# A change to a kernel

A Trainium2 kernel in raw Bass. Each change is traced through the code before it is run; then its result is given, and at the end why.

## The inputs

From the reference program:

~~~python
D_MODEL = 1024
BATCH = 1
SEQ = 512
DEPTH = 2
GRID_W = 64
CTX_LEN = 256
HEAD_DIM = 64
BRANCH_WIDTH = D_MODEL // 2
N_BRANCH = 4
NA_HEADS = BRANCH_WIDTH // HEAD_DIM
NA_KR = 8
NA_KC = 16
SW_HEADS = BRANCH_WIDTH // HEAD_DIM
SW_KV_HEADS = 2
SW_WINDOW = 128
SW_BLOCK = 128
GLA_HEADS = 4
GLA_DK = BRANCH_WIDTH // 2
GLA_DV = BRANCH_WIDTH
GLA_RANK = 16
GLA_TAU = 16.0
GLA_CHUNK = 64
HY_WIDTH = BRANCH_WIDTH
HY_CONV = 3
HY_EMB = 33
HY_FFN = 64
HY_TARGET = 1e-2
HY_FAST_PCT = 0.3
HY_SLOW_PCT = 1.5
ROPE_BASE = 10000.0
EPS = 1e-6
NEG_INF = -1e30
F32 = jnp.float32
IN_WIDTHS = (
    BRANCH_WIDTH, BRANCH_WIDTH, BRANCH_WIDTH, BRANCH_WIDTH,
    BRANCH_WIDTH, SW_KV_HEADS * HEAD_DIM, SW_KV_HEADS * HEAD_DIM, BRANCH_WIDTH,
    GLA_DK, GLA_DK, GLA_DV, GLA_RANK, GLA_RANK, BRANCH_WIDTH,
    3 * HY_WIDTH, BRANCH_WIDTH,
    N_BRANCH * D_MODEL,
)
IN_TOTAL = sum(IN_WIDTHS)
kernel_name = "hybrid_dit_parallel_mixers"
_drawn_inputs = setup_inputs
def setup_inputs(seed: int = 0) -> dict:
    key = jax.random.key(seed)
    ks = jax.random.split(key, 28)
    nrm = lambda k, shape, scale: jax.random.normal(k, shape, jnp.float32) * scale
    d = D_MODEL
    return {
        "x": nrm(ks[0], (BATCH, SEQ, d), 1.0),
        "c": nrm(ks[1], (BATCH, d), 1.0),
        "ctx": nrm(ks[2], (BATCH, CTX_LEN, d), 1.0),
        "c_ctx": nrm(ks[3], (d,), 1.0),
        "norm_w": 1.0 + nrm(ks[4], (DEPTH, d), 0.02),
        "w_mod": nrm(ks[5], (DEPTH, d, 3 * d), d ** -0.5),
        "b_mod": nrm(ks[6], (DEPTH, 3 * d), 0.01),
        "w_in": nrm(ks[7], (DEPTH, d, IN_TOTAL), d ** -0.5),
        "rpb": nrm(ks[8], (DEPTH, NA_HEADS, 2 * NA_KR - 1, 2 * NA_KC - 1), 0.5),
        "sink": nrm(ks[9], (DEPTH, SW_HEADS), 0.5),
        "w_alpha_up": nrm(ks[10], (DEPTH, 2, GLA_RANK, GLA_DK), GLA_RANK ** -0.5),
        "b_alpha": nrm(ks[11], (DEPTH, 2, GLA_DK), 0.1),
        "gla_norm_w": 1.0 + nrm(ks[12], (DEPTH, GLA_DV // GLA_HEADS), 0.02),
        "conv_w": nrm(ks[13], (DEPTH, HY_CONV, 3 * HY_WIDTH), HY_CONV ** -0.5),
        "conv_b": nrm(ks[14], (DEPTH, 3 * HY_WIDTH), 0.01),
        "filt_w1": nrm(ks[15], (DEPTH, HY_EMB, HY_FFN), HY_EMB ** -0.5),
        "filt_b1": nrm(ks[16], (DEPTH, HY_FFN), 0.1),
        "filt_w2": nrm(ks[17], (DEPTH, HY_FFN, HY_FFN), HY_FFN ** -0.5),
        "filt_b2": nrm(ks[18], (DEPTH, HY_FFN), 0.1),
        "filt_w3": nrm(ks[19], (DEPTH, HY_FFN, HY_FFN), HY_FFN ** -0.5),
        "filt_b3": nrm(ks[20], (DEPTH, HY_FFN), 0.1),
        "filt_freq": 1.0 + nrm(ks[21], (DEPTH, HY_FFN), 0.02),
        "filt_wout": nrm(ks[22], (DEPTH, HY_FFN, 2 * HY_WIDTH), HY_FFN ** -0.5),
        "filt_bias": nrm(ks[23], (DEPTH, HY_WIDTH), 0.5),
        "w_branch": nrm(ks[24], (DEPTH, N_BRANCH, BRANCH_WIDTH, d), BRANCH_WIDTH ** -0.5),
        "w_out": nrm(ks[25], (DEPTH, d, d), d ** -0.5),
        "final_norm_w": 1.0 + nrm(ks[26], (d,), 0.02),
    }
def setup_inputs(seed=0):
    import zlib
    import numpy as np
    out = dict(_drawn_inputs(seed))
    spreads = {}
    factors = {'b_mod': 2.842,
     'sink': 8.0,
     'b_alpha': 2.767,
     'gla_norm_w': 7.987,
     'conv_b': 22.799,
     'filt_freq': 8.0,
     'final_norm_w': 8.388,
     'rpb': 5.449}
    for name, (base, spread) in spreads.items():
        noise = np.random.default_rng([zlib.crc32(name.encode()), seed]).standard_normal(out[name].shape)
        drawn = base * np.exp(spread * noise) if base else spread * noise
        out[name] = __import__('jax').numpy.asarray(drawn.astype(out[name].dtype))
    for name, factor in factors.items():
        out[name] = (out[name] * factor).astype(out[name].dtype)
    return out
~~~

## The kernel

This version passes the check below. Parts that the changes do not touch are left out, as marked.

~~~python
import math
from contextlib import ExitStack
import numpy as np
import concourse.bass as bass
from concourse import mybir
F32 = mybir.dt.float32
F32R = mybir.dt.float32r
BF16 = mybir.dt.bfloat16
I32 = mybir.dt.int32
ALU = mybir.AluOpType
ACT = mybir.ActivationFunctionType
AX = mybir.AxisListType.X
D_MODEL, SEQ, CTX, DEPTH = 1024, 512, 256, 2
T = SEQ + CTX
KT = D_MODEL // 128
# ... lines 16 to 19 left out
EPS = 1e-6
# ... lines 21 to 30 left out
TILES = {
    "D": [("u", i, UH + 128 * i, False) for i in range(12)] + [("gd", i, GH + 128 * i, False) for i in range(4)],
    "C": [("lr", 0, LRF, True)] + [("kg", i, KG + 128 * i, True) for i in range(2)]
         + [("qg", i, QG + 128 * i, False) for i in range(2)] + [("vg", i, VG + 128 * i, True) for i in range(4)]
         + [("gg", i, GG + 128 * i, False) for i in range(4)],
    "A": [("ka", i, KA + 128 * i, True) for i in range(4)] + [("va", i, VA + 128 * i, True) for i in range(4)]
# ... lines 37 to 40 left out
MIXERS = ("D", "C", "A", "B")
BRANCH = {"A": 0, "B": 1, "C": 2, "D": 3}
# ... lines 43 to 60 stand in the diff
        order += [("proj", L, "out", m) for m in range(KT)]
    return order
ORDER = tile_order()
POS = {key: n for n, key in enumerate(ORDER)}
SPLITS = [key for key in ORDER if key[0] in ("proj", "gate")]
# ... lines 66 to 71 left out
X_AT = 13312
# ... lines 73 to 79 stand in the diff
NSQ, NRS = 19456, 25600
MACC, MGATE, MPROD = 19456, 25600, (12288, 27136)
FZE, FH0, FH1, FT, FABS = KSPEC, KSPEC + 512, KSPEC + 1024, KSPEC + 1536, KSPEC + 2048
FHF, FHB, FDEC = ZSPEC, ZSPEC + 2048, HV
# ... lines 84 to 92 stand in the diff
          bias, rope, rot, alpha_w, masks_f, masks_b, masks_u, x_mid, v_mid, out):
    with ExitStack() as ctx:
        def sb(name, shape, dt=F32):
            return ctx.enter_context(nc.sbuf_tensor(name, shape, dt))
        def sem(name):
            return ctx.enter_context(nc.semaphore(name))
# ... lines 99 to 105 left out
        ones, ident = const_f[:, 0:128], const_f[:, 128:256]
        ident_b = sb("ident_b", [128, 128], BF16)
        bmask = sb("bmask", [128, 2, 128], BF16)
        cmask = sb("cmask", [128, 2, T], BF16)
        umask = sb("umask", [128, 2, 128], I32)
        alt = const_f[:, 256:257]
        rotm = sb("rotm", [128, 128])
        aw = sb("aw", [32, 512])
# ... lines 114 to 119 stand in the diff
        gend = sb("gend", [128, 2, 12])
        pf = ctx.enter_context(nc.psum_tensor("psum", [128, 8 * 512], F32))
        def at(off, *shape):
            n = int(np.prod(shape))
            v = ar[:, off:off + n]
            if len(shape) == 1:
                return v
            names = "abcd"[:len(shape)]
            return v.rearrange(f"p ({' '.join(names)}) -> p {' '.join(names)}",
                               **{k: s for k, s in zip(names, shape)})
        y = {b: at(Y_AT[b], 4, T) for b in MIXERS}
        slot_tile = ring[:, :, :].rearrange("p s (k m) -> p s k m", k=KT)
        slot_br = ring[:, :, :].rearrange("p s (b k m) -> p s b k m", b=2, k=4)
        ring_full = [sem(f"ring_full{s}") for s in range(SLOTS)]
        ring_read = [sem(f"ring_read{s}") for s in range(SLOTS)]
# ... lines 135 to 137 left out
        first_in = sem("first_in")
# ... lines 139 to 144 stand in the diff
        h_ready = sem("h_ready")
        v_tr = sem("v_tr")
        v_done = sem("v_done")
# ... lines 148 to 150 left out
        aw_in = sem("aw_in")
        x_in = sem("x_in")
        x_saved = sem("x_saved")
# ... lines 154 to 163 left out
        norm_ps = sem("norm_ps")
        norm_ms = sem("norm_ms")
# ... lines 166 to 174 left out
        hy_out = sem("hy_out")
        gl_alpha = sem("gl_alpha")
        gl_z = sem("gl_z")
        gl_ln = sem("gl_ln")
# ... lines 179 to 184 stand in the diff
        gl_kv = sem("gl_kv")
        gl_state = sem("gl_state")
        gl_qk = sem("gl_qk")
        gl_at = sem("gl_at")
        gl_atc = sem("gl_atc")
# ... lines 190 to 195 stand in the diff
        vblk_in = sem("vblk_in")
# ... lines 197 to 220 left out
        def slot(key):
            return POS[key] % SLOTS
        def turns(key):
            return POS[key] // SLOTS + 1
        def wait_used(eng, key):
            if key[0] == "gate":
                eng.wait_ge(mg_unit, MG(key[1]) + 4 * key[2] + key[3] + 1)
            else:
                eng.wait_ge(tile_ready, tile_no[key[1:]] + 1)
        def next_split(key, ahead=2):
            n = SPLIT_NO[key] + ahead
# ... lines 232 to 238 stand in the diff
            return (t % 2) * 1024
        def wait_tile(eng, L, name, i):
            t = tile_no[L, name, i]
            eng.wait_ge(drained[t % 2], t // 2 + 1)
# ... lines 243 to 269 left out
        for L in range(DEPTH):
# ... lines 271 to 275 left out
        hy_runs = [(0, False), (0, True), (1, False)]
# ... lines 277 to 381 left out
        def _(pe):
# ... lines 383 to 396 stand in the diff
                return pe.matmul(out, w_lo[:, w, k, :], h_hi[:, k, src], start=False, stop=last)
            def transpose_values(L, mixer, what, i):
                n = value_no(L, what, i)
                wait_tile(pe, L, what, i)
                if n:
                    pe.wait_ge(v_done, n)
                v = at(VT_AT[mixer] + T * (n % 2), T)
                for tt in range(6):
# ... lines 405 to 411 stand in the diff
                    key = ("proj", L, what, i)
                    t = tile_no[L, what, i]
                    pe.wait_ge(ring_read[slot(key)], turns(key))
                    if t >= 2:
                        pe.wait_ge(drained[t % 2], t // 2)
                    for c0, c1 in ((0, SEQ), (SEQ, width(L, need))):
                        if c1 == c0:
                            continue
                        for k in range(KT):
                            if n == 0 and mixer == "D" and c0 == 0:
                                pe.wait_ge(h_ready, 2 * KT * L + k + 1)
                            mm = split_product(pf[:, pair(t) + c0:pair(t) + c1], SPLIT_NO[key] % 2, slice(c0, c1), k,
# ... lines 424 to 441 stand in the diff
                h3, wo = at(FH0, 512)[0:64, :], at(FWO, 1024)[0:64, :]
                if step < 3:
# ... lines 444 to 490 left out
            def hyena(run):
# ... lines 492 to 521 left out
                for cc in range(4):
                    if cc >= 2:
                        pe.wait_ge(hy_out, 4 * run + cc - 1)
                    for j in range(2 * nt):
# ... lines 526 to 558 stand in the diff
                        base = 2048 if d == 0 else 0
# ... lines 560 to 568 left out
                    for e in range(2):
                        rows = slice(64 * e, 64 * e + 64)
                        for d in range(2):
                            pe.wait_ge(gl_state, 2 * N + e + 1)
                            pe.wait_ge(gl_qk, 2 * N + d + 1)
                            base = (2048 if e == 0 else 0) + 1024 * d
                            for tt in range(nto):
                                mm = pe.matmul(pf[:, base + 128 * tt:base + 128 * tt + 128],
                                               E[rows, d, 1, 128 * tt:128 * tt + 128], E[rows, d, 0, 128 * tt:128 * tt + 128],
                                               start=True, stop=True)
# ... lines 579 to 585 stand in the diff
                        for tt in range(nto):
                            o = pf[:, base + 128 * tt:base + 128 * tt + 128]
                            pe.matmul(o, v[:, tt, vc], A[:, e, 0, 128 * tt:128 * tt + 128], start=True, stop=False)
                            pe.matmul(o, v[:, tt, vc], A[:, e, 1, 128 * tt:128 * tt + 128], start=False, stop=False)
                            for p in range(2):
                                for d in range(2):
                                    mm = pe.matmul(o[:, 64 * p:64 * p + 64], S[rows, d, state_slot(d, 2 * tt + p), :],
# ... lines 593 to 606 stand in the diff
# ... lines 607 to 751 left out
            for step in range(filter_steps(4)):
                filter_step(HYN[False], 0, step)
                mod_tile(*MOD_AT["start"][step], "start")
            barrier(pe, PH(0, "filter"))
# ... lines 756 to 761 stand in the diff
# ... lines 762 to 780 left out
        def _(act):
# ... lines 782 to 791 left out
            def drain(L, mixer):
                for n, (what, i, _, need) in enumerate(TILES[mixer]):
# ... lines 794 to 820 left out
                    else:
                        off = {"ka": AK, "qb": BQ, "kb": BK, "qg": GQ, "kg": GK}[what]
                        drain_tile(L, what, i, need, at(off + T * i, T)[:, 0:w], ACT.Copy,
# ... lines 824 to 829 stand in the diff
                if step < 3:
                    act.wait_ge(filt_dve, bd + step + 1)
# ... lines 832 to 852 left out
            def hyena(run):
# ... lines 854 to 862 left out
                for j in range(2 * c["nt"]):
# ... lines 864 to 901 stand in the diff
                u0 = unit0[L, mixer]
                p_at = AP_ if A else BTMP
# ... lines 904 to 967 left out
            for L in range(DEPTH):
# ... lines 969 to 974 left out
                barrier(act, PH(L, "D"))
                if L < DEPTH - 1:
                    for step in range(filter_steps(2)):
                        filter_step(HYN[True], 1, step)
                    hyena(2 * L + 1)
# ... lines 980 to 986 stand in the diff
                attention(L, "B")
                merge(L)
            for k in range(KT):
                wait_tile(act, DEPTH - 1, "out", k)
                act.activation(at(NSQ, KT, T)[:, k, 0:SEQ], at(X_AT, KT, T)[:, k, 0:SEQ], ACT.Square).then_inc(fin_sq, 1)
            act.wait_ge(norm_ms, DEPTH + 1)
            act.activation(at(MGATE, SEQ), at(MGATE, SEQ), ACT.Sqrt).then_inc(norm_rt, 1)
        @block.vector
        def _(dve):
            chain = [0]
            def link(ins):
                chain[0] += 1
                ins.then_inc(dve_chain, 1)
                dve.wait_ge(dve_chain, chain[0])
            def filter_step(c, run, step):
# ... lines 1002 to 1035 left out
                else:
# ... lines 1037 to 1045 left out
                    if j == 2 * nt - 1:
                        dve.wait_ge(filt_pe, bp + 3 + 6 * nt + 1)
                        dve.wait_ge(filt_dve, FD(run) + 3 + 4 * nt + 3)
                        dve.tensor_tensor(ks[0:1, nt, :], pf[0:1, 2048:2560], rl[0:1, :], ALU.mult).then_inc(filt_dve, 1)
            def low_part(n):
                key = SPLITS[n]
# ... lines 1052 to 1099 stand in the diff
                dst = (at(HX0, 4, T), at(HZ, 4, T), at(HV, 4, T))[i // 4][:, i % 4, :]
                src = pf[:, pair(t):pair(t) + T]
                dve.wait_ge(conv_ready, 12 * L + i + 1)
                for c0, c1 in segs:
                    ins = dve.scalar_tensor_tensor(dst[:, c0 + 1:c1], src[:, c0:c1 - 1], par[:, P_CW + i:P_CW + i + 1],
# ... lines 1105 to 1110 left out
            def project(L, mixer):
# ... lines 1112 to 1119 left out
                for j, (what, i, _, _) in enumerate(tiles):
# ... lines 1121 to 1123 left out
                    if what == "gd":
# ... lines 1125 to 1129 left out
                        dve.tensor_tensor(z, z, at(HV, 4, T)[:, i, 0:w], ALU.mult).then_inc(hy_z, 1)
                    if j >= 2 and tiles[j - 2][0] in VALUES:
# ... lines 1132 to 1137 stand in the diff
                        add_bias(0, 2 * KT, MOD_TILES)
            def hyena(run):
# ... lines 1140 to 1161 left out
                for cc in range(4):
                    dve.wait_ge(hy_inv, 4 * run + cc + 1)
                    zz, xx, yy = z[:, cc, c0:c0 + n], x0[:, cc, c0:c0 + n], y["D"][:, cc, c0:c0 + n]
                    dve.scalar_tensor_tensor(zz, zz, par[:, P_FB + cc:P_FB + cc + 1],
                                             pf[:, 512 * (4 + cc % 2):512 * (4 + cc % 2) + n], ALU.mult, ALU.add)\
                        .then_inc(hy_out, 1)
# ... lines 1168 to 1211 stand in the diff
                        for s in range(11):
                            n = chunk_at(d, s)
                            kv = pf[:, base + 1024 * (n % 2) + 128 * (n // 2):base + 1024 * (n % 2) + 128 * (n // 2) + 128]
                            ins = dve.scalar_tensor_tensor(S[:, d, s + 1, :], S[:, d, s, :], gend[:, d, n:n + 1], kv,
# ... lines 1216 to 1219 left out
                    for e in range(2):
                        for d in range(2):
                            dve.wait_ge(gl_at, 4 * N + 2 * e + d + 1)
                            base = (2048 if e == 0 else 0) + 1024 * d
# ... lines 1224 to 1241 stand in the diff
                dve.wait_ge(rope_in, 16 * (L + 1))
# ... lines 1243 to 1321 left out
            def merge(L):
# ... lines 1323 to 1350 left out
                for m in range(KT):
# ... lines 1352 to 1355 left out
                    for c, (c0, c1) in enumerate(((0, SEQ), (SEQ, w))):
                        if c1 > c0:
                            ins = dve.scalar_tensor_tensor(x[:, m, c0:c1], pf[:, pair(t) + c0:pair(t) + c1],
# ... lines 1359 to 1361 left out
                dve.memset(rmx[:, 2 + i:3 + i], 0.0).then_inc(mg_prod, 1)
# ... lines 1363 to 1368 stand in the diff
                    dve.wait_ge(par_in, 16 * L)
# ... lines 1370 to 1397 left out
    def tile(w, c0, n=128):
# ... lines 1399 to 1402 left out
    def weights(kind, L, a, b=None):
# ... lines 1404 to 1412 left out
        c0 = start[a, b]
# ... lines 1414 to 1432 left out
    for col, name in ((P_FREQ, "filt_freq"), (P_B1, "filt_b1"), (P_B2, "filt_b2"), (P_B3, "filt_b3")):
# ... lines 1434 to 1442 left out
    for j, c0 in enumerate(NATTEN_COL0):
        col, kcol = NKC * j + c, c0 + ck
        first = np.clip(col - NKC // 2, 0, GRID_W - NKC)
# ... lines 1446 to 1486 left out
    tt = np.arange(T)
# ... lines 1488 to 1533 left out
~~~

## The check

Each version is built for the chip and then run in the instruction-level simulator with its race detector on. The run must end, and the outputs must be finite and agree with the reference within bounds. A version can fail by a data race, a semaphore race, a deadlock, NaN or inf, wrong values, a read of memory that it has not written, or a refusal by the build. The simulator fills memory that was never written with NaN and refuses most reads of bytes that still belong to an earlier tile.

## Change 1, to the kernel above

~~~diff
--- before.py
+++ after.py
@@ -43,18 +43,24 @@
 MOD_TILES = 3 * KT
 BRANCH_TILES = 6
 MOD_AT = {"start": [(0, m) for m in range(2 * KT)],
-          "D": [(0, m) for m in range(2 * KT, MOD_TILES)] + [(1, m) for m in range(8)],
+          "norm": [(0, m) for m in range(2 * KT, 2 * KT + 5)],
+          "D": [(0, m) for m in range(2 * KT + 5, MOD_TILES)] + [(1, m) for m in range(8)],
           "C": [(1, m) for m in range(8, 21)],
           "A": [(1, m) for m in range(21, MOD_TILES)]}
+MOD_PLACES = ("start", "norm", "D", "C", "A")
+MOD_NO = {lm: n for n, lm in enumerate(lm for p in MOD_PLACES for lm in MOD_AT[p])}
+def riders(L, place, i):
+    if L or place not in MOD_AT:
+        return []
+    first = 2 if place == "A" else 0
+    return MOD_AT[place][i - first:i - first + 1] if i >= first else []
 def tile_order():
-    order = [("mod",) + lm for lm in MOD_AT["start"]]
+    order = [("mod",) + lm for lm in MOD_AT["start"] + MOD_AT["norm"]]
     for L in range(DEPTH):
         for b in MIXERS:
-            extra = MOD_AT.get(b, []) if L == 0 else []
             for i, ti in enumerate(TILES[b]):
                 order.append(("proj", L) + ti[:2])
-                if i < len(extra):
-                    order.append(("mod",) + extra[i])
+                order += [("mod",) + lm for lm in riders(L, b, i)]
         for m in range(KT):
             order += [("gate", L, m, 0), ("gate", L, m, 1), ("branch", L, m, 0),
                       ("gate", L, m, 2), ("gate", L, m, 3), ("branch", L, m, 1)]
@@ -73,7 +79,7 @@
 HX0, HZ, HV = 13312, 16384, 19456
 ZSPEC, HTMP = 22528, 26624
 LR, GQ, GK, GV, GE, GS, GL, GAT = 6144, 6912, 8448, 9984, 13056, 17664, 20736, 23808
-GR, GO = GL + 1536, (GL + 2304, 26880)
+GSQ, GO = (LR, GQ), (GK, 26880)
 AQ, AK, AV, AVB, ABIAS, AP_, APT, AO = 9216, 12288, 15360, (15360, 16384, 18432, 19456), 20480, 24576, 25856, 27136
 BQ, BK, BV, BROPE, BTMP = 12288, 15360, 16128, 16896, 17920
 VT_AT = {"C": GL, "A": AP_, "B": BTMP + 3072}
@@ -84,9 +90,10 @@
 FW, FWO = KSPEC + 3072, HTMP
 P_NORM, P_BMOD, P_CW, P_CB, P_FB, P_BA, P_GN, P_FREQ, P_B1, P_B2, P_B3, P_SINK, P_FIN, P_C, P_W = (
     0, 8, 32, 68, 80, 84, 88, 89, 90, 91, 92, 93, 101, 109, 125)
-MOD_COL = {"start": 3 * 512, "D": 7 * 512, "C": 7 * 512, "A": 7 * 512}
+MOD_COL = {"start": 3 * 512, "norm": 2 * 512, "D": 7 * 512, "C": 7 * 512, "A": 7 * 512}
 NORM_COL = 4 * 512
 VALUES = ("va", "vb", "vg")
+ALPHA_AT = {2: (0, 0), 3: (0, 1), 10: (1, 0), 11: (1, 1)}
 def gate_place(v):
     return BRANCH_TILES * (v // 4) + (0, 1, 3, 4)[v % 4]
 def build(nc, wstream, xT, params, zembT, filt_w, filt_wout, decay, dft, dft_c, idft, idft_c,
@@ -114,6 +121,7 @@
         par = sb("par", [128, P_W])
         csil = sb("csil", [128, 8, 2])
         mod = sb("mod", [128, DEPTH, MOD_TILES, 2])
+        mod_row = sb("mod_row", [2, 2, 128])
         nscale = sb("nscale", [128, 8, 2])
         stat = sb("stat", [128, 2, 4, 8])
         rmx = sb("rmx", [128, 4])
@@ -139,6 +147,8 @@
         par_first = sem("par_first")
         par_in = sem("par_in")
         csil_ready = sem("csil_ready")
+        row_done = sem("row_done")
+        mod_tr = sem("mod_tr")
         mod_done = sem("mod_done")
         norm_t = sem("norm_t")
         h_high = sem("h_high")
@@ -179,6 +189,7 @@
         gl_cum = sem("gl_cum")
         gl_rest = sem("gl_rest")
         gl_exp = sem("gl_exp")
+        gl_exp2 = sem("gl_exp2")
         gl_ke = sem("gl_ke")
         gl_tr = sem("gl_tr")
         gl_ket = sem("gl_ket")
@@ -190,6 +201,7 @@
         gl_o = sem("gl_o")
         gl_sq = sem("gl_sq")
         gl_ss = sem("gl_ss")
+        gl_rd = sem("gl_rd")
         gl_ms = sem("gl_ms")
         gl_rt = sem("gl_rt")
         gl_fin = sem("gl_fin")
@@ -232,7 +244,6 @@
             return n if n < len(SPLITS) else None
         def value_no(L, what, i):
             return 9 * L + {"vg": 0, "va": 4, "vb": 8}[what] + i
-        mod_places = [p for p in ("start",) + MIXERS if p in MOD_AT]
         def width(L, needed):
             return T if L < DEPTH - 1 or needed else SEQ
         def pair(t):
@@ -383,14 +394,24 @@
             def mod_tile(L, m, place):
                 key = ("mod", L, m)
                 j = MOD_AT[place].index((L, m))
-                if j == 0 and place != "start":
-                    pe.wait_ge(mod_done, mod_places.index(place))
+                if j == 0 and MOD_PLACES.index(place) >= 2:
+                    pe.wait_ge(mod_done, MOD_PLACES.index(place))
+                if j >= 2:
+                    pe.wait_ge(row_done, MOD_NO[L, m] - 1)
                 pe.wait_ge(ring_full[slot(key)], 16 * turns(key))
-                col = MOD_COL[place] + 2 * j
+                col = MOD_COL[place] + 128 * (j % 2)
                 for k in range(KT):
-                    mm = pe.matmul(pf[:, col:col + 2], slot_tile[:, slot(key), k, :], csil[:, k, :],
+                    mm = pe.matmul(pf[0:2, col:col + 128], csil[:, k, :], slot_tile[:, slot(key), k, :],
                                    start=(k == 0), stop=(k == KT - 1))
                 mm.then_inc(ring_read[slot(key)], 1)
+                if j:
+                    mod_column(place, j - 1)
+                if j == len(MOD_AT[place]) - 1:
+                    mod_column(place, j)
+            def mod_column(place, j):
+                pe.wait_ge(row_done, MOD_NO[MOD_AT[place][j]] + 1)
+                col = MOD_COL[place] + 256 + 2 * j
+                pe.matmul(pf[:, col:col + 2], mod_row[:, j % 2, :], ident[0:2, 0:2], start=True, stop=True).then_inc(mod_tr, 1)
             def split_product(out, w, src, k, first, last):
                 pe.matmul(out, w_hi[:, w, k, :], h_hi[:, k, src], start=first, stop=False)
                 pe.matmul(out, w_hi[:, w, k, :], h_lo[:, k, src], start=False, stop=False)
@@ -405,7 +426,6 @@
                     mm = pe.transpose(pf[:, 2048 + 128 * tt:2048 + 128 * tt + 128], v[:, 128 * tt:128 * tt + 128], ident[:, :])
                 mm.then_inc(v_tr, 1)
             def project(L, mixer, tiles):
-                extra = MOD_AT.get(mixer, []) if L == 0 else []
                 turned = None
                 for n in tiles:
                     what, i, _, need = TILES[mixer][n]
@@ -424,18 +444,23 @@
                                                k == 0, k == KT - 1)
                     mm.then_inc(tile_ready, 1)
                     if mixer == "A" and n == 0:
-                        pe.wait_ge(gl_ms, 4 * (L + 1))
+                        gla_squares(L, 1)
+                    if mixer == "A" and n == 1:
+                        pe.wait_ge(gl_rd, 4 * (L + 1))
                     if turned:
                         transpose_values(L, mixer, *turned)
                     turned = (what, i) if what in VALUES else None
+                    if mixer == "C" and n in ALPHA_AT:
+                        gla_alpha(L, *ALPHA_AT[n])
                     if mixer == "C" and n < 2:
                         continue
-                    for lm in extra[0:3] if (mixer, n) == ("C", 2) else extra[n:n + 1]:
-                        mod_tile(*lm, mixer)
+                    for i in range(3) if (mixer, n) == ("C", 2) else (n,):
+                        for lm in riders(L, mixer, i):
+                            mod_tile(*lm, mixer)
                     if (L, mixer) == (1, "D"):
                         filter_step(HYN[False], 2, n)
-                if extra and n == len(TILES[mixer]) - 1:
-                    pe.wait_ge(mod_done, mod_places.index(mixer) + 1)
+                if L == 0 and mixer in MOD_AT and n == len(TILES[mixer]) - 1:
+                    pe.wait_ge(mod_done, MOD_PLACES.index(mixer) + 1)
             def filter_step(c, run, step):
                 nt, n = c["nt"], c["n"]
                 base_d, base_a = FD(run), FA(run)
@@ -526,33 +551,53 @@
                         mm = pe.matmul(pf[:, 512 * (4 + cc % 2):512 * (4 + cc % 2) + n], zs[:, j, 128 * cc:128 * cc + 128],
                                        inv[:, j, :], start=(j == 0), stop=(j == 2 * nt - 1))
                     mm.then_inc(hy_inv, 1)
+            def gla_alpha(L, hp, d):
+                N = 2 * L + hp
+                lr = at(LR, T)
+                if (hp, d) == (0, 0):
+                    wait_tile(pe, L, "lr", 0)
+                    pe.wait_ge(aw_in, 16 * (L + 1))
+                    pe.wait_ge(hy_out, 4 * len([r for r in hy_runs if r[0] <= L]))
+                elif d == 0:
+                    pe.wait_ge(v_done, value_no(L, "vg", 3) + 1)
+                else:
+                    pe.wait_ge(gl_z, 2 * N + 1)
+                c0 = 128 * (2 * d + hp)
+                pe.matmul(pf[:, 2048:2048 + SEQ], aw[:, c0:c0 + 128], lr[0:32, 0:SEQ], start=True, stop=True)
+                pe.matmul(pf[:, 2048 + SEQ:2048 + T], aw[:, c0:c0 + 128], lr[0:32, SEQ:T],
+                          start=True, stop=True).then_inc(gl_alpha, 1)
+            def gla_turn(L, hp):
+                N = 2 * L + hp
+                for d in range(2):
+                    pe.wait_ge(gl_ke, 2 * N + d + 1)
+                    for tt in range(6):
+                        mm = pe.transpose(pf[:, 1024 * d + 128 * tt:1024 * d + 128 * tt + 128],
+                                          at(GE, 2, 3, T)[:, d, 2, 128 * tt:128 * tt + 128], ident[:, :])
+                    mm.then_inc(gl_tr, 1)
+            def gla_squares(L, hp):
+                N, oc = 2 * L + hp, width(L, False)
+                for e in range(2):
+                    base = 2048 + 1024 * e
+                    pe.wait_ge(gl_sq, 2 * N + e + 1)
+                    for c0, c1 in ((0, SEQ), (SEQ, oc)):
+                        if c1 > c0:
+                            mm = pe.matmul(pf[:, base + c0:base + c1], ones[:, :], at(GSQ[e], T)[:, c0:c1], start=True, stop=True)
+                    mm.then_inc(gl_ss, 1)
             def gla(L):
                 oc = width(L, False)
                 nto = oc // 128
-                q, k, v = at(GQ, 2, T), at(GK, 2, T), at(GV, 6, 512)
-                lr = at(LR, T)
+                v = at(GV, 6, 512)
                 E = at(GE, 2, 3, T)
                 S = at(GS, 2, 12, 128)
                 A = at(GAT, 2, 2, T)
                 wait_tile(pe, L, "gg", 3)
                 wait_tile(pe, L, "gg", 2)
-                pe.wait_ge(v_done, value_no(L, "vg", 3) + 1)
-                pe.wait_ge(aw_in, 16 * (L + 1))
+                pe.wait_ge(gl_z, 4 * L + 4)
+                gla_turn(L, 0)
                 for hp in range(2):
                     N = 2 * L + hp
-                    if N:
-                        pe.wait_ge(gl_fin, 2 * N)
-                    for d in range(2):
-                        c0 = 128 * (2 * d + hp)
-                        pe.matmul(pf[:, 1024 * d:1024 * d + SEQ], aw[:, c0:c0 + 128], lr[0:32, 0:SEQ], start=True, stop=True)
-                        pe.matmul(pf[:, 1024 * d + SEQ:1024 * d + T], aw[:, c0:c0 + 128], lr[0:32, SEQ:T],
-                                  start=True, stop=True).then_inc(gl_alpha, 1)
-                    for d in range(2):
-                        pe.wait_ge(gl_ke, 2 * N + d + 1)
-                        for tt in range(6):
-                            mm = pe.transpose(pf[:, 1024 * d + 128 * tt:1024 * d + 128 * tt + 128],
-                                              E[:, d, 2, 128 * tt:128 * tt + 128], ident[:, :])
-                        mm.then_inc(gl_tr, 1)
+                    if hp:
+                        pe.wait_ge(gl_rd, 2 * N)
                     pe.wait_ge(gl_ket, 2 * N + 2)
                     for d in range(2):
                         ket = E[:, d, 2, :].rearrange("p (t f) -> p t f", t=6)
@@ -579,7 +624,7 @@
                             mm.then_inc(gl_at, 1)
                     for e in range(2):
                         rows = slice(64 * e, 64 * e + 64)
-                        base = 2048 if e == 0 else 0
+                        base = 2048 + 1024 * e
                         vc = slice(128 * (2 * hp + e), 128 * (2 * hp + e) + 128)
                         pe.wait_ge(gl_atc, 4 * N + 2 * e + 2)
                         pe.wait_ge(gl_state, 2 * N + 2)
@@ -593,14 +638,9 @@
                                                    E[rows, d, 0, 128 * tt + 64 * p:128 * tt + 64 * p + 64],
                                                    start=False, stop=(p == 1 and d == 1))
                         mm.then_inc(gl_o, 1)
-                    for e in range(2):
-                        base = 3072 if e == 0 else 2048
-                        pe.wait_ge(gl_sq, 2 * N + e + 1)
-                        sq = at(GL, 2, T)[:, e, :]
-                        for c0, c1 in ((0, SEQ), (SEQ, oc)):
-                            if c1 > c0:
-                                mm = pe.matmul(pf[:, base + c0:base + c1], ones[:, :], sq[:, c0:c1], start=True, stop=True)
-                        mm.then_inc(gl_ss, 1)
+                    if hp == 0:
+                        gla_squares(L, 0)
+                        gla_turn(L, 1)
             def rotary(L):
                 for i in range(5):
                     wait_tile(pe, L, *(("qb", i) if i < 4 else ("kb", 0)))
@@ -756,6 +796,8 @@
             for L in range(DEPTH):
                 norm(L)
                 if L == 0:
+                    for lm in MOD_AT["norm"]:
+                        mod_tile(*lm, "norm")
                     pe.wait_ge(mask_in, 16 * 5)
                 project(L, "D", range(16))
                 hyena(2 * L)
@@ -824,6 +866,13 @@
                                    scale=HD ** -0.5 if what[0] == "q" else 1.0)
                     if (L, mixer) == (1, "D"):
                         filter_step(HYN[False], 2, n)
+                    if mixer == "C" and n in (4, 12):
+                        gla_log(L, n // 12)
+                    if mixer == "C" and n in (6, 7):
+                        gla_decay(L, 0, n - 6)
+                        gla_decay_rest(L, 0, n - 6)
+                    if mixer == "A" and n in (1, 2):
+                        gla_root(L, 1, n - 1)
             def filter_step(c, run, step):
                 nt, n = c["nt"], c["n"]
                 bd = FD(run)
@@ -864,38 +913,53 @@
                     act.wait_ge(hy_spec, HZS(run) + j + 1)
                     act.activation(at(ZSPEC, 8, 512)[:, j, :], pf[:, 512 * (6 + j % 2):512 * (7 + j % 2)], ACT.Copy)\
                         .then_inc(hy_zs, 1)
+            def gla_log(L, hp):
+                N = 2 * L + hp
+                zb = [at(GL + 1536 * d, T) for d in range(2)]
+                lb = [at(GL + 1536 * d + T, T) for d in range(2)]
+                for d in range(2):
+                    act.wait_ge(gl_z, 2 * N + d + 1)
+                    act.activation(lb[d], zb[d], ACT.Abs).then_inc(gl_ln, 1)
+                for d in range(2):
+                    act.wait_ge(gl_ln, 6 * N + d + 1)
+                    act.activation(lb[d], lb[d], ACT.Exp, scale=-1.0).then_inc(gl_ln, 1)
+                for d in range(2):
+                    act.wait_ge(gl_ln, 6 * N + d + 3)
+                    act.activation(lb[d], lb[d], ACT.Ln, bias=1.0).then_inc(gl_ln, 1)
+            def gla_decay(L, hp, d):
+                E, lb = at(GE, 2, 3, T), at(GL + 1536 * d + T, T)
+                act.wait_ge(gl_cum, 4 * L + 2 * hp + d + 1)
+                act.activation(E[:, d, 0, :], lb, ACT.Exp, scale=1.0 / 16)
+                act.activation(E[:, d, 1, :], lb, ACT.Exp, scale=-1.0 / 16).then_inc(gl_exp, 1)
+            def gla_decay_rest(L, hp, d):
+                act.wait_ge(gl_rest, 4 * L + 2 * hp + d + 1)
+                act.activation(at(GE, 2, 3, T)[:, d, 2, :], at(GL + 1536 * d, T), ACT.Exp, scale=1.0 / 16).then_inc(gl_exp2, 1)
+            def gla_root(L, hp, e):
+                act.wait_ge(gl_ms, 4 * L + 2 * hp + e + 1)
+                r = at(GSQ[e], T)[:, 0:width(L, False)]
+                act.activation(r, r, ACT.Sqrt).then_inc(gl_rt, 1)
             def gla(L):
                 oc = width(L, False)
-                E = at(GE, 2, 3, T)
                 for hp in range(2):
                     N = 2 * L + hp
                     for d in range(2):
-                        zb, lb = at(GL + 1536 * d, T), at(GL + 1536 * d + T, T)
-                        act.wait_ge(gl_z, 2 * N + d + 1)
-                        act.activation(lb, zb, ACT.Abs).then_inc(gl_ln, 1)
-                        act.wait_ge(gl_ln, 6 * N + 3 * d + 1)
-                        act.activation(lb, lb, ACT.Exp, scale=-1.0).then_inc(gl_ln, 1)
-                        act.wait_ge(gl_ln, 6 * N + 3 * d + 2)
-                        act.activation(lb, lb, ACT.Ln, bias=1.0).then_inc(gl_ln, 1)
-                    for d in range(2):
-                        zb, lb = at(GL + 1536 * d, T), at(GL + 1536 * d + T, T)
-                        act.wait_ge(gl_cum, 2 * N + d + 1)
-                        act.activation(E[:, d, 0, :], lb, ACT.Exp, scale=1.0 / 16)
-                        act.activation(E[:, d, 1, :], lb, ACT.Exp, scale=-1.0 / 16)
-                        act.wait_ge(gl_rest, 2 * N + d + 1)
-                        act.activation(E[:, d, 2, :], zb, ACT.Exp, scale=1.0 / 16).then_inc(gl_exp, 1)
-                    for d in range(2):
                         act.wait_ge(gl_tr, 2 * N + d + 1)
-                        act.activation(E[:, d, 2, :], pf[:, 1024 * d:1024 * d + T], ACT.Copy).then_inc(gl_ket, 1)
+                        act.activation(at(GE, 2, 3, T)[:, d, 2, :], pf[:, 1024 * d:1024 * d + T], ACT.Copy).then_inc(gl_ket, 1)
+                    if hp == 0:
+                        act.wait_ge(gl_kv, 2 * N + 2)
+                        gla_decay_rest(L, 1, 0)
+                        gla_decay_rest(L, 1, 1)
+                    else:
+                        gla_decay(L, 1, 0)
+                        gla_decay(L, 1, 1)
+                        gla_root(L, 0, 0)
+                        gla_root(L, 0, 1)
+                        act.wait_ge(gl_fin, 2 * N)
                     for e in range(2):
-                        base = 2048 if e == 0 else 0
+                        base = 2048 + 1024 * e
                         act.wait_ge(gl_o, 2 * N + e + 1)
                         act.activation(at(GO[e], T)[:, 0:oc], pf[:, base:base + oc], ACT.Copy)
-                        act.activation(at(GL, 2, T)[:, e, 0:oc], pf[:, base:base + oc], ACT.Square).then_inc(gl_sq, 1)
-                    for e in range(2):
-                        act.wait_ge(gl_ms, 2 * N + e + 1)
-                        r = at(GR, T)[:, 0:oc]
-                        act.activation(r, r, ACT.Sqrt).then_inc(gl_rt, 1)
+                        act.activation(at(GSQ[e], T)[:, 0:oc], pf[:, base:base + oc], ACT.Square).then_inc(gl_sq, 1)
             def attention(L, mixer):
                 A = mixer == "A"
                 us = units(mixer, L)
@@ -980,7 +1044,6 @@
                     barrier(act, PH(L, "Dc"))
                 drain(L, "C")
                 gla(L)
-                act.wait_ge(gl_fin, 4 * (L + 1))
                 drain(L, "A")
                 attention(L, "A")
                 drain(L, "B")
@@ -1052,48 +1115,65 @@
                 dve.wait_ge(split_hi, n + 1)
                 dve.tensor_tensor(w_lo[:, n % 2], slot_tile[:, slot(key)], w_hi[:, n % 2].bitcast(F32), ALU.subtract)\
                     .then_inc(ring_read[slot(key)], 1)
+            def mod_products(L, m):
+                key, n = ("mod", L, m), MOD_NO[L, m]
+                place = [p for p in MOD_PLACES if (L, m) in MOD_AT[p]][0]
+                j = MOD_AT[place].index((L, m))
+                dve.wait_ge(ring_read[slot(key)], turns(key))
+                if n:
+                    dve.wait_ge(mod_tr, max(1, n - 1))
+                col = MOD_COL[place] + 128 * (j % 2)
+                dve.tensor_copy(mod_row[:, j % 2, :], pf[0:2, col:col + 128]).then_inc(row_done, 1)
             def modulation(place):
-                key = ("mod",) + MOD_AT[place][-1]
-                dve.wait_ge(ring_read[slot(key)], turns(key))
+                dve.wait_ge(mod_tr, MOD_NO[MOD_AT[place][-1]] + 1)
                 for L in range(DEPTH):
                     ms = [m for l, m in MOD_AT[place] if l == L]
                     if ms:
-                        c0 = MOD_COL[place] + 2 * MOD_AT[place].index((L, ms[0]))
+                        c0 = MOD_COL[place] + 256 + 2 * MOD_AT[place].index((L, ms[0]))
                         ins = dve.tensor_copy(mod[:, L, ms[0]:ms[-1] + 1, :],
                                               pf[:, c0:c0 + 2 * len(ms)].rearrange("p (m c) -> p m c", c=2))
                 ins.then_inc(mod_done, 1)
-                dve.wait_ge(mod_done, mod_places.index(place) + 1)
+                dve.wait_ge(mod_done, MOD_PLACES.index(place) + 1)
             def add_bias(L, m0, m1):
                 for c in range(2):
                     link(dve.tensor_tensor(mod[:, L, m0:m1, c], mod[:, L, m0:m1, c], par[:, P_BMOD + m0:P_BMOD + m1], ALU.add))
             def norm(L, x):
                 rstd = at(NRS, T)
-                dve.wait_ge(norm_ps, L + 1)
-                link(dve.tensor_scalar(rstd, pf[:, NORM_COL:NORM_COL + T], 1.0 / D_MODEL, EPS, ALU.mult, ALU.add))
-                dve.reciprocal(rstd, rstd).then_inc(norm_ms, 1)
                 if L == 0:
                     modulation("start")
                 add_bias(L, 0, 2 * KT if L == 0 else MOD_TILES)
                 for c in range(2):
                     link(dve.scalar_tensor_tensor(nscale[:, :, c], mod[:, L, KT:2 * KT, c], 1.0, par[:, P_NORM:P_NORM + KT],
                                                   ALU.add, ALU.mult))
+                dve.wait_ge(norm_ps, L + 1)
+                link(dve.tensor_scalar(rstd, pf[:, NORM_COL:NORM_COL + T], 1.0 / D_MODEL, EPS, ALU.mult, ALU.add))
+                dve.reciprocal(rstd, rstd).then_inc(norm_ms, 1)
+                if L == 0:
+                    mod_products(*MOD_AT["norm"][0])
+                else:
+                    dve.wait_ge(x_saved, 16 * KT * L)
                 dve.wait_ge(norm_rt, L + 1)
-                if L:
-                    dve.wait_ge(x_saved, 16 * KT * L)
-                for k in range(KT):
+                def scaled(k):
                     for c, (c0, c1) in enumerate(((0, SEQ), (SEQ, T))):
                         ins = dve.scalar_tensor_tensor(x[:, k, c0:c1], x[:, k, c0:c1], nscale[:, k, c:c + 1], rstd[:, c0:c1],
                                                        ALU.mult, ALU.mult)
                     ins.then_inc(norm_t, 1)
+                scaled(0)
+                scaled(1)
                 for k in range(KT):
                     dve.wait_ge(h_high, 2 * KT * L + k + 1)
                     for c, (c0, c1) in enumerate(((0, SEQ), (SEQ, T))):
                         ins = dve.scalar_tensor_tensor(h_lo[:, k, c0:c1], x[:, k, c0:c1], mod[:, L, k, c:c + 1],
                                                        h_hi[:, k, c0:c1].bitcast(F32), ALU.add, ALU.subtract)
                     ins.then_inc(h_ready, 1)
+                    if k + 2 < KT:
+                        scaled(k + 2)
+                    if L == 0 and k % 2 == 0:
+                        mod_products(*MOD_AT["norm"][k // 2 + 1])
                 if L == 0:
                     low_part(0)
                     low_part(1)
+                    modulation("norm")
             def conv(L, i):
                 segs = ((0, SEQ), (SEQ, T))[:2 if L < DEPTH - 1 else 1]
                 t = tile_no[L, "u", i]
@@ -1132,6 +1212,25 @@
                         values(*tiles[j - 2][:2])
                     if (L, mixer) == (1, "D"):
                         filter_step(HYN[False], 2, j)
+                    if mixer == "C":
+                        if j in ALPHA_AT:
+                            gla_z(L, *ALPHA_AT[j])
+                        if j in (4, 5):
+                            gla_cum(L, 0, j - 4)
+                        if j in (8, 9):
+                            gla_rest_keys(L, 0, j - 8)
+                            gla_queries(L, 0, j - 8)
+                    if mixer == "A" and j < 4:
+                        if j == 0:
+                            gla_mean(L, 1, 0)
+                            gla_mean(L, 1, 1)
+                        else:
+                            (gla_inverse if j < 3 else gla_finish)(L, 1, (j - 1) % 2)
+                            if j == 3:
+                                gla_finish(L, 1, 1)
+                    for r in (() if mixer == "C" and j < 2 else range(3) if (mixer, j) == ("C", 2) else (j,)):
+                        for lm in riders(L, mixer, r):
+                            mod_products(*lm)
                 if L == 0 and mixer in MOD_AT:
                     modulation(mixer)
                     if mixer == "D":
@@ -1168,44 +1267,67 @@
                     dve.wait_ge(hy_out, 4 * run + cc + 1)
                     link(dve.tensor_tensor(yy, yy, xx, ALU.mult))
                     link(dve.tensor_tensor(yy, yy, zz, ALU.mult))
+            def gla_z(L, hp, d):
+                dve.wait_ge(gl_alpha, 4 * L + 2 * hp + d + 1)
+                dve.tensor_scalar(at(GL + 1536 * d, T), pf[:, 2048:2048 + T],
+                                  par[:, P_BA + 2 * d + hp:P_BA + 2 * d + hp + 1], None, ALU.add).then_inc(gl_z, 1)
+            def gla_cum(L, hp, d):
+                N = 2 * L + hp
+                zb, lb = at(GL + 1536 * d, T), at(GL + 1536 * d + T, T)
+                dve.wait_ge(gl_ln, 6 * N + d + 5)
+                link(dve.scalar_tensor_tensor(zb, zb, 0.0, lb, ALU.min, ALU.subtract))
+                if d == 0:
+                    dve.tensor_tensor_scan(lb, cmask[:, 0, :], zb, 0.0, ALU.mult, ALU.add).then_inc(gl_cum, 1)
+                else:
+                    dve.tensor_tensor_scan(lb[:, ::-1], cmask[:, 1, ::-1], zb[:, ::-1], 0.0, ALU.mult, ALU.add)\
+                        .then_inc(gl_cum, 1)
+                dve.wait_ge(gl_cum, 2 * N + d + 1)
+                l3 = lb.rearrange("p (n c) -> p n c", c=64)
+                end = l3[:, :, 63:64] if d == 0 else l3[:, :, 0:1]
+                dve.tensor_tensor(zb.rearrange("p (n c) -> p n c", c=64), end.to_broadcast([128, 12, 64]), l3,
+                                  ALU.subtract).then_inc(gl_rest, 1)
+            def gla_rest_keys(L, hp, d):
+                e2 = at(GE, 2, 3, T)[:, d, 2, :]
+                dve.wait_ge(gl_exp2, 4 * L + 2 * hp + d + 1)
+                dve.tensor_tensor(e2, e2, at(GK, 2, T)[:, hp, :], ALU.mult).then_inc(gl_ke, 1)
+            def gla_queries(L, hp, d):
+                oc = width(L, False)
+                E = at(GE, 2, 3, T)
+                dve.wait_ge(gl_exp, 4 * L + 2 * hp + d + 1)
+                e3 = E[:, d, 0, :].rearrange("p (n c) -> p n c", c=64)
+                dve.tensor_tensor(E[:, d, 1, :], E[:, d, 1, :], at(GK, 2, T)[:, hp, :], ALU.mult)
+                link(dve.tensor_copy(gend[:, d, :], e3[:, :, 63 if d == 0 else 0]))
+                dve.tensor_tensor(E[:, d, 0, 0:oc], E[:, d, 0, 0:oc], at(GQ, 2, T)[:, hp, 0:oc], ALU.mult).then_inc(gl_qk, 1)
+            def gla_mean(L, hp, e):
+                oc, base = width(L, False), 2048 + 1024 * e
+                dve.wait_ge(gl_ss, 4 * L + 2 * hp + e + 1)
+                dve.tensor_scalar(at(GSQ[e], T)[:, 0:oc], pf[:, base:base + oc], 1.0 / 128, EPS, ALU.mult, ALU.add)\
+                    .then_inc(gl_rd, 1)
+            def gla_inverse(L, hp, e):
+                r = at(GSQ[e], T)[:, 0:width(L, False)]
+                dve.wait_ge(gl_rd, 4 * L + 2 * hp + e + 1)
+                dve.reciprocal(r, r).then_inc(gl_ms, 1)
+            def gla_finish(L, hp, e):
+                oc, n = width(L, False), 4 * L + 2 * hp + e + 1
+                r, o, yy = at(GSQ[e], T)[:, 0:oc], at(GO[e], T)[:, 0:oc], y["C"][:, 2 * hp + e, 0:oc]
+                dve.wait_ge(gl_rt, n)
+                link(dve.scalar_tensor_tensor(o, o, par[:, P_GN:P_GN + 1], r, ALU.mult, ALU.mult))
+                dve.tensor_tensor(yy, yy, o, ALU.mult).then_inc(gl_fin, 1)
             def gla(L):
                 oc = width(L, False)
-                q, k = at(GQ, 2, T), at(GK, 2, T)
-                E = at(GE, 2, 3, T)
                 S = at(GS, 2, 12, 128)
                 A = at(GAT, 2, 2, T)
-                link(dve.memset(A, 0.0))
+                dve.memset(A, 0.0)
                 link(dve.memset(S[:, :, 0, :], 0.0))
+                gla_cum(L, 1, 0)
+                gla_cum(L, 1, 1)
                 wait_tile(dve, L, "gg", 3)
                 wait_tile(dve, L, "gg", 2)
                 for hp in range(2):
                     N = 2 * L + hp
-                    for d in range(2):
-                        zb, lb = at(GL + 1536 * d, T), at(GL + 1536 * d + T, T)
-                        dve.wait_ge(gl_alpha, 2 * N + d + 1)
-                        dve.tensor_scalar(zb, pf[:, 1024 * d:1024 * d + T], par[:, P_BA + 2 * d + hp:P_BA + 2 * d + hp + 1], None,
-                                          ALU.add).then_inc(gl_z, 1)
-                    for d in range(2):
-                        zb, lb = at(GL + 1536 * d, T), at(GL + 1536 * d + T, T)
-                        dve.wait_ge(gl_ln, 6 * N + 3 * d + 3)
-                        link(dve.scalar_tensor_tensor(zb, zb, 0.0, lb, ALU.min, ALU.subtract))
-                        if d == 0:
-                            dve.tensor_tensor_scan(lb, cmask[:, 0, :], zb, 0.0, ALU.mult, ALU.add).then_inc(gl_cum, 1)
-                        else:
-                            dve.tensor_tensor_scan(lb[:, ::-1], cmask[:, 1, ::-1], zb[:, ::-1], 0.0, ALU.mult, ALU.add)\
-                                .then_inc(gl_cum, 1)
-                        dve.wait_ge(gl_cum, 2 * N + d + 1)
-                        l3 = lb.rearrange("p (n c) -> p n c", c=64)
-                        end = l3[:, :, 63:64] if d == 0 else l3[:, :, 0:1]
-                        dve.tensor_tensor(zb.rearrange("p (n c) -> p n c", c=64), end.to_broadcast([128, 12, 64]), l3,
-                                          ALU.subtract).then_inc(gl_rest, 1)
-                    for d in range(2):
-                        dve.wait_ge(gl_exp, 2 * N + d + 1)
-                        e3 = E[:, d, 0, :].rearrange("p (n c) -> p n c", c=64)
-                        dve.tensor_tensor(E[:, d, 2, :], E[:, d, 2, :], k[:, hp, :], ALU.mult).then_inc(gl_ke, 1)
-                        dve.tensor_tensor(E[:, d, 1, :], E[:, d, 1, :], k[:, hp, :], ALU.mult)
-                        link(dve.tensor_copy(gend[:, d, :], e3[:, :, 63 if d == 0 else 0]))
-                        dve.tensor_tensor(E[:, d, 0, 0:oc], E[:, d, 0, 0:oc], q[:, hp, 0:oc], ALU.mult).then_inc(gl_qk, 1)
+                    if hp:
+                        gla_queries(L, 1, 0)
+                        gla_queries(L, 1, 1)
                     for d in range(2):
                         dve.wait_ge(gl_kv, 2 * N + d + 1)
                         base = 2048 if d == 0 else 0
@@ -1224,18 +1346,16 @@
                             dve.copy_predicated(A[:, e, d, 0:oc].rearrange("p (t i) -> p t i", i=128),
                                                 umask[:, d:d + 1, :].to_broadcast([128, oc // 128, 128]),
                                                 pf[:, base:base + oc].rearrange("p (t i) -> p t i", i=128)).then_inc(gl_atc, 1)
-                    for e in range(2):
-                        base = 3072 if e == 0 else 2048
-                        r = at(GR, T)[:, 0:oc]
-                        o = at(GO[e], T)[:, 0:oc]
-                        yy = y["C"][:, 2 * hp + e, 0:oc]
-                        dve.wait_ge(gl_ss, 2 * N + e + 1)
-                        link(dve.tensor_scalar(r, pf[:, base:base + oc], 1.0 / 128, EPS, ALU.mult, ALU.add))
-                        dve.reciprocal(r, r).then_inc(gl_ms, 1)
-                        dve.wait_ge(gl_rt, 2 * N + e + 1)
-                        link(dve.scalar_tensor_tensor(o, o, par[:, P_GN:P_GN + 1], r, ALU.mult, ALU.mult))
-                        dve.tensor_tensor(yy, yy, o, ALU.mult).then_inc(gl_fin, 1)
-                        dve.wait_ge(gl_fin, 2 * N + e + 1)
+                    if hp == 0:
+                        for d in range(2):
+                            gla_rest_keys(L, 1, d)
+                        for e in range(2):
+                            gla_mean(L, 0, e)
+                    else:
+                        for e in range(2):
+                            gla_inverse(L, 0, e)
+                        for e in range(2):
+                            gla_finish(L, 0, e)
             def rotary(L):
                 cs = at(BROPE, 2, 512)
                 t = at(BTMP, 512)
@@ -1363,6 +1483,7 @@
             dve.wait_ge(par_first, 16)
             for step in range(filter_steps(4)):
                 filter_step(HYN[False], 0, step)
+                mod_products(*MOD_AT["start"][step])
             barrier(dve, PH(0, "filter"))
             for L in range(DEPTH):
                 if L:
~~~

### Trace

1. The diff, hunk by hunk.
 - Order tables: a "norm" place (5 tiles), `MOD_NO` and `riders`.
 - Addresses: `GR` goes; `GSQ = (LR, GQ)`, `GO = (GK, 26880)`. `GL` and `VT_AT` stay.
 - `MOD_COL` gains "norm" at 1024 (bank 2). `ALPHA_AT` is new.
 - New `mod_row` [2,2,128], and semaphores `row_done`, `mod_tr`, `gl_exp2`, `gl_rd`.
 - PE: mod tiles come out as rows, then `mod_column` turns each row. Alpha, key turns and squares become functions, some called inside `project`.
 - ACT: `gla_log`, `gla_decay`, `gla_decay_rest` and `gla_root` are called inside `drain`. The wait on `gl_fin` after `gla` goes.
 - DVE: `mod_products`, a reordered `norm`, and gla pieces inside `project`.
 - `gla` on PE, ACT and DVE is rearranged to match. The start loop gains `mod_products`.

2. mod_row reuse. Place lengths are 16, 5, 11, 13, 3, so `MOD_NO` starts at 0, 16, 21, 32, 45. Tile n writes `mod_row[:, j % 2, :]`, last read by the column of tile n-2, and the wait is `mod_tr >= max(1, n - 1)`. For n=3 that is 2, so column 1 is done. At n=21 (D, j=0) row 0 was last used by tile 20 (j=4), which needs 21, while the line waits for 20. `modulation("norm")` earlier on DVE waited for `MOD_NO + 1` = 21. The SBUF reuse closes.

3. Are the PSUM rows of the mod tiles ordered by bank? Tile 16 (norm, j=0) is written at columns 1024:1152, tile 17 at 1152:1280, both in bank 2 and on partitions 0 and 1. DVE waits for `ring_read` of tile 16 and copies `pf[0:2, 1024:1152]`. PE goes on to tile 17 with j=1, so `if j >= 2` puts no `row_done` wait there; only `ring_full` holds it. A middle trip: tile 19 (j=3) waits `row_done >= 18`, meaning tiles 0 to 17 are copied, while the copy of 18 may be running in the same bank.
 The column writes have the same form. `mod_column` of tile 18 needs `row_done` 19, and the DVE copy of tile 19 needs only `mod_tr >= 18`, which that column does not gate. The Trainium skill's PSUM page says that a TensorE write and a VectorE read on one bank and quadrant collide even at disjoint columns. This is an unordered bank access.

4. GL during the C projection. `GL` = 20736 and T = 768. `gla_z(L, 0, d)` writes `zb` at GL + 1536*d, so zb[0] = 20736:21504. `lb[0]` is 21504:22272, zb[1] is 22272:23040, lb[1] is 23040:23808.
 `VT_AT = {"C": GL, ...}` is an unchanged line, and PE reads the values before transposing from `at(VT_AT[mixer] + T * (n % 2), T)`. With `value_no` 0 to 3 for vg at L=0, vg 0 and 2 sit at 20736:21504, vg 1 and 3 at 21504:22272. Those are exactly zb[0] and lb[0]. Are the two uses apart in time?

5. The C tile order is lr (0), kg (1, 2), qg (3, 4), vg (5 to 8), gg (9 to 12). DVE runs `gla_z(L,0,0)` at j=2, `gla_z(L,0,1)` at j=3, and `gla_cum(L,0,0)` at j=4, after `gl_ln >= 5`. ACT runs `gla_log(L,0)` after draining n=4, then drains n=5, vg 0. `gla_cum` reads and rewrites zb[0] after ACT's last `Ln`. ACT, once the logs are issued, needs tile 5 to be ready before filling the value buffer, and nothing printed makes it wait for `gl_cum` or `gl_rest` there. The first printed wait on `gl_cum` stands in `gla_decay` at n=6, after that tile's own drain. The value drain itself lies in lines 794 to 820, which are left out, but PE's reader fixes its address.

6. The order within one engine makes the same point. At n=6 ACT first drains vg 1, whose buffer is 21504:22272, and then runs `gla_decay(L, 0, 0)`, which reads `lb` at GL + T = 21504 as the cumulative sum. `gla_decay_rest(L, 0, 0)` at n=6 reads zb[0] at 20736, where vg 0 was drained at n=5. So for d=0 DVE's scan and difference share these bytes with the values.
 Could DVE be sure to come first or last? PE's `transpose_values` for vg 0 waits for the drain and reads 20736:21504; DVE's `gla_cum` difference writes that range with only `gl_ln` and `gl_cum` before it. At L=1, where no mod tiles ride, neither waits for the other in the printed lines. Projection tile 5 on PE is split two ahead by DVE, so tile 5's low part is issued before `gla_cum` at j=4 and does not place the drain after it. The overlap stays open.

7. Step 6 treats d=0 only; d=1 lies at 22272:23808 and is untouched by vg. For hp=1, `gla_alpha(L,1,0)` waits `v_done` for vg 3, so `gla_z` there starts after the last transposition. That wait shows the sharing being guarded for hp=1 and not for hp=0.

8. Other places, briefly. `gla_squares(L,1)` uses bank 7 at 3584:3840; the "A" mod tiles start at n=2, after `gl_rd >= 4*(L+1)` at n=1, so that closes. `GSQ[0]` on LR is written after all alpha products, and `GSQ[1]` on the hp=0 half of GQ after its queries are made; both are ordered through `gl_o`. `GO[0]` is the hp=0 half of GK, last read in `gla_rest_keys` and `gla_queries` for hp=0. `GO[1]`, at 26880:27648, clears `AP_` with its value buffers, which end at 26112. `ABIAS` loads over GL depend on unprinted waits.

9. Deadlock in norm: DVE copies tile 16, scales k=0 and 1, then copies one further tile at each even k. PE needs only those copies. `scaled` runs two tiles ahead of `h_high`, so no cycle appears.

10. Weighing. The bank overlap of step 3 comes first in the run and is unordered. The overlay of vg on zb[0] and lb[0] would also give wrong numbers, but it too is an unordered access by ACT, PE and DVE. A race detector reports either before the outputs are compared, so a data race is the expected first failure.

Verdict before the run: it fails with a data race (chance of passing: 6 in 100).

### Result

The version failed with a data race.

~~~text
PsumBankConflict: PSUM bank conflict (core 0): DVE READ(psum) and the earlier PE WRITE(psum) both use PSUM bank 3, partitions 0-31, and nothing orders them: the earlier instruction is PE instruction #18 and engine DVE is only synchronized with PE instructions through #9.
Prior Instruction I-305 :  PE Matmult out=[dt.float32@psum_set+1664:[[4096, 2], [1, 128]]] in=[dt.float32@ring_set+1920:[[6144, 128], [1, 128]], dt.float32@csil_set+14:[[16, 128], [1, 2]]] start_tensor_calc=False stop_tensor_calc=True tile_size=(128, 32) tile_position=(0, 0)  update:S[ring_read1]++1
Current Instruction I-12705 : DVE TensorCopy wait:S[ring_read0]>=1 out=[dt.float32@mod_row_set:[[256, 2], [1, 128]]] in=[dt.float32@psum_set+1536:[[4096, 2], [1, 128]]]  update:S[row_done]++1
~~~

## Trying a fix

Step 3 found it: DVE's copy at 1536 meets PE #18, tile 1's row at 1664, in bank 3. Each column must follow its row's copy and precede the next row. Steps 4 to 6's overlay needs value buffers off `GL`; `GAT` is idle until `gla`.

~~~diff
--- before.py
+++ after.py
@@ -83,5 +83,5 @@
 AQ, AK, AV, AVB, ABIAS, AP_, APT, AO = 9216, 12288, 15360, (15360, 16384, 18432, 19456), 20480, 24576, 25856, 27136
 BQ, BK, BV, BROPE, BTMP = 12288, 15360, 16128, 16896, 17920
-VT_AT = {"C": GL, "A": AP_, "B": BTMP + 3072}
+VT_AT = {"C": GAT, "A": AP_, "B": BTMP + 3072}
 NSQ, NRS = 19456, 25600
 MACC, MGATE, MPROD = 19456, 25600, (12288, 27136)
@@ -397,6 +397,6 @@
                 if j == 0 and MOD_PLACES.index(place) >= 2:
                     pe.wait_ge(mod_done, MOD_PLACES.index(place))
-                if j >= 2:
-                    pe.wait_ge(row_done, MOD_NO[L, m] - 1)
+                if j:
+                    mod_column(place, j - 1)
                 pe.wait_ge(ring_full[slot(key)], 16 * turns(key))
                 col = MOD_COL[place] + 128 * (j % 2)
@@ -405,6 +405,4 @@
                                    start=(k == 0), stop=(k == KT - 1))
                 mm.then_inc(ring_read[slot(key)], 1)
-                if j:
-                    mod_column(place, j - 1)
                 if j == len(MOD_AT[place]) - 1:
                     mod_column(place, j)
~~~

PE now waits for the copy of row j-1, writes its column, then row j; the `ring_read` increment of row j covers that column for DVE. No copy waits on a later tile, so no cycle appears. Values at 23808:25344 are all transposed before DVE clears `A` there. The main risks are the value drain's address, likely `VT_AT`, and left-out waits on the DMA loads and on `ident`, which the first race may hide. Chance of passing: 66 in 100.

The patched version passed the check.

The run passes with the bank race gone; the patched version was not run on a chip. The reorder cures it, giving up the overlap of DVE's copy of row j-1 with PE's row j. A column need not precede the next row, as the try says: with each row still after the copy before it, the copy of the next row could wait for that column through `mod_tr`. The `VT_AT` move was not tested alone, and its fault never showed; it rests partly on the left-out value drain. "`GAT` is idle until `gla`" is false of the D phase: `ZSPEC`, 22528:26624, covers part of it.

## Why change 1 failed

The deciding rule is by bank and quadrant: a PE write and a DVE read there need an order even at disjoint columns. Before change 1, `modulation` read a place's bank only after its last tile, and PE's next place waited for `mod_done`, so no copy ran between tiles.

The result on a chip could be harmed too: the Trainium skill's PSUM page reports `PSUM_COLLISION` for such a pair.

The trace in hindsight. The forecast before the first run was right. Step 3 decided it: bank rule, missing `row_done` wait at j=1, copy held only by `ring_read`. It followed "norm", tiles 16 and 17 in bank 2; the run stopped earlier, at "start", tiles 0 and 1 in bank 3, on the same lines.

Step 5 is false in "after ACT's last `Ln`": `gl_ln` >= 5 is the first of two `Ln`, the d=0 one; the sixth increment is d=1's.

Step 6's clash of vg 0 and 1 with `zb[0]` and `lb[0]` (20736:22272) was shown by no run. It rests partly on the left-out value drain, and its remark on the split rests on left-out lines too.

To carry over. When a change makes one engine copy PSUM between another engine's matmuls, check by bank and quadrant, not by column, that each copy is ordered with every access the other engine makes there, starting with the trips that a condition such as `j >= 2` leaves without a wait.
